# A change to a kernel

A Trainium2 kernel in raw Bass. Each change is traced through the code before it is run; then its result is given, and at the end why.

## The inputs

From the reference program:

~~~python
D_MODEL = 1024
BATCH = 1
SEQ = 128
DEPTH = 1
DEC_BATCH = 1
DEC_SEQ = 1024
PAST_LEN = 128
GRID_W = 64
NH = 4
DK = 128
DV = 256
D_A = NH * DV
CHUNK = 64
POOL_WINDOWS = (2, 4, 8, 16)
POOL_GROUP = 128
D_POOL = POOL_GROUP * len(POOL_WINDOWS)
D_FF = 2816
CONV_W = 3
EPS = 1e-6
IN_SIZES = (NH * DK, NH * DK, D_A, D_A, 2 * NH, 2 * NH, D_POOL, D_MODEL, D_MODEL)
IN_COLS = int(sum(IN_SIZES))
IN_SPLIT_POINTS = [int(s) for s in np.cumsum(IN_SIZES)[:-1]]
kernel_name = 'bidir_mlstm_pool_hybrid_diffusion_step'
_drawn_inputs = setup_inputs
def setup_inputs(seed: int = 0) -> dict:
    key = jax.random.key(seed)
    ks = jax.random.split(key, 32)
    nrm = lambda kk, shape, s: jax.random.normal(kk, shape, jnp.float32) * s
    gain = lambda kk, shape: 1.0 + 0.05 * jax.random.normal(kk, shape, jnp.float32)
    b_i = -1.0 + 0.1 * jax.random.normal(ks[10], (DEPTH, 2 * NH), jnp.float32)
    b_f = jnp.linspace(3.0, 6.0, 2 * NH, dtype=jnp.float32)[None, :] + 0.1 * jax.random.normal(ks[11], (DEPTH, 2 * NH), jnp.float32)
    return {
        'x_prompt': nrm(ks[0], (BATCH, SEQ, D_MODEL), 1.0),
        'x_sample': nrm(ks[1], (DEC_BATCH, DEC_SEQ, D_MODEL), 1.0),
        'state_C': nrm(ks[2], (DEC_BATCH, DEPTH, 2, NH, DK, DV), DK ** -0.5),
        'state_n': nrm(ks[3], (DEC_BATCH, DEPTH, 2, NH, DK), DK ** -0.5),
        'state_m': nrm(ks[4], (DEC_BATCH, DEPTH, 2, NH), 0.5),
        'c': nrm(ks[5], (DEC_BATCH, D_MODEL), 1.0),
        'c_ctx': nrm(ks[6], (D_MODEL,), 1.0),
        'w_ada': nrm(ks[7], (DEPTH, D_MODEL, 6 * D_MODEL), 0.5 * D_MODEL ** -0.5),
        'b_ada': nrm(ks[8], (DEPTH, 6 * D_MODEL), 0.02),
        'g_pre_mix': gain(ks[9], (DEPTH, D_MODEL)),
        'g_post_mix': gain(ks[12], (DEPTH, D_MODEL)),
        'g_pre_ffn': gain(ks[13], (DEPTH, D_MODEL)),
        'g_post_ffn': gain(ks[14], (DEPTH, D_MODEL)),
        'w_in': nrm(ks[15], (DEPTH, D_MODEL, IN_COLS), D_MODEL ** -0.5),
        'b_gates': jnp.concatenate([b_i, b_f], axis=-1),
        'g_head': gain(ks[16], (DEPTH, NH, DV)),
        'w_pool': nrm(ks[17], (DEPTH, len(POOL_WINDOWS), POOL_GROUP, POOL_GROUP), POOL_GROUP ** -0.5),
        'pool_scale': 1.0 + 0.1 * jax.random.normal(ks[18], (DEPTH, D_POOL), jnp.float32),
        'w_br_a': nrm(ks[19], (DEPTH, D_A, D_MODEL), D_A ** -0.5),
        'w_br_b': nrm(ks[20], (DEPTH, D_POOL, D_MODEL), D_POOL ** -0.5),
        'w_out': nrm(ks[21], (DEPTH, D_MODEL, D_MODEL), D_MODEL ** -0.5),
        'w_up': nrm(ks[22], (DEPTH, D_MODEL, 2 * D_FF), D_MODEL ** -0.5),
        'conv_w': nrm(ks[23], (DEPTH, CONV_W, 2 * D_FF), CONV_W ** -0.5),
        'conv_b': nrm(ks[24], (DEPTH, 2 * D_FF), 0.02),
        'w_down': nrm(ks[25], (DEPTH, D_FF, D_MODEL), D_FF ** -0.5),
    }
def setup_inputs(seed=0):
    import zlib
    import numpy as np
    out = dict(_drawn_inputs(seed))
    spreads = {}
    factors = {'state_C': 8.0,
     'state_n': 8.0,
     'state_m': 8.0,
     'g_post_mix': 3.6,
     'g_pre_ffn': 2.813,
     'g_post_ffn': 3.944,
     'g_head': 6.949,
     'conv_b': 7.567,
     'pool_scale': 2.842}
    for name, (base, spread) in spreads.items():
        noise = np.random.default_rng([zlib.crc32(name.encode()), seed]).standard_normal(out[name].shape)
        drawn = base * np.exp(spread * noise) if base else spread * noise
        out[name] = __import__('jax').numpy.asarray(drawn.astype(out[name].dtype))
    for name, factor in factors.items():
        out[name] = (out[name] * factor).astype(out[name].dtype)
    return out
~~~

## The kernel

This version passes the check below. Parts that the changes do not touch are left out, as marked.

~~~python
import numpy as np
import concourse.bass as bass
from concourse import mybir
F32 = mybir.dt.float32
F32R = mybir.dt.float32r
BF16 = mybir.dt.bfloat16
ALU = mybir.AluOpType
ACT = mybir.ActivationFunctionType
P = 128
DM = 1024
KD = DM // P
CTX = 128
LAT = 1024
T = CTX + LAT
NT = T // P
NB = 3
BW = T // NB
TB = BW // P
NH = 4
DK = 128
# ... lines 21 to 28 left out
QSCALE = DK ** -0.5
NEG = -1e30
# ... lines 31 to 39 stand in the diff
    out = np.zeros((P, H_COLS), np.float32)
    out[:, H_ID:H_ID + P] = np.eye(P)
# ... lines 42 to 49 left out
    for g, win in enumerate(WINDOWS):
        for kind, cols in enumerate((CTX, ROW)):
# ... lines 52 to 57 left out
            at = H_POOL + (2 * g + kind) * P
            out[:, at:at + P] = m
# ... lines 60 to 67 stand in the diff
        if h + 1 < NH:
# ... lines 69 to 75 left out
def build(nc, x_prompt, x_sample, state_C, state_n, state_m, c, c_ctx, w_ada, b_ada, g_pre_mix, g_post_mix,
          g_pre_ffn, g_post_ffn, w_in, b_gates, g_head, w_pool, pool_scale, w_br_a, w_br_b, w_out, w_up,
          conv_w, conv_b, w_down, consts, y_prompt, y_sample, new_C, new_n, new_m):
    mains, SEG = plan()
    NM = len(mains)
    POOL_SPLIT = {SEG + NT * (NH - 1) + 5 + n: groups for n, groups in enumerate(((0,), (1,), (2, 3)))}
    NORM_AT = {SEG + NT * (h + 1) + 1: h for h in range(NH - 1)}
    NORM_AT[NM - 1] = NH - 1
    RS = 3
# ... lines 85 to 97 stand in the diff
    for s in range(1, NM):
        raw_items.append(("unit", s))
        if s in ADA_AT:
# ... lines 101 to 103 left out
    raw_of = {it: n for n, it in enumerate(raw_items)}
    N_FF = len(raw_items)
    def raw_n(s):
# ... lines 107 to 112 stand in the diff
    for d in range(KD):
# ... lines 114 to 117 left out
    uses = []
    use_of = {}
    for m, (kind, idx) in enumerate(mains):
        if m in TURN_AT:
            h, j = TURN_AT[m]
            use_of[("hm", 2 * h + j)] = len(uses)
            uses.append("hm")
        use_of[("main", m)] = len(uses)
        uses.append(kind)
# ... lines 127 to 134 stand in the diff
        uses.append("hm")
    Q_P1 = 3 * len(uses)
# ... lines 137 to 144 stand in the diff
        off = base[0] if at is None else at
        if at is None:
            base[0] += (size + 31) // 32 * 32
        return nc.alloc_sbuf_tensor_at(name, shape, dt, offset=off)
    ident = place("ident", [P, P])
    vT = place("vT", [P, NV])
    modT = place("modT", [P, 48, 2])
    condT = place("condT", [P, 2, KD])
    coefA1 = place("coefA1", [P, KD, 2])
# ... lines 154 to 156 left out
    stat = place("stat", [P, 4, NT])
# ... lines 158 to 161 left out
    H_hi = place("H_hi", [P, KD, T], F32R)
    H_lo = place("H_lo", [P, KD, T], F32R)
    ring_hi = place("ring_hi", [P, RS, 1024], F32R)
    ring_lo = place("ring_lo", [P, RS, 1024], F32R)
    raw = place("raw", [P, RS, 1024])
    R = base[0]
    qT, kT, vaug, hm = [None, None], [None, None], [None, None], [None, None]
    for i in range(2):
        base_of_head1 = base[0]
        qT[i] = place(f"qT{i}", [P, T])
        kT[i] = place(f"kT{i}", [P, T])
# ... lines 173 to 178 left out
    stage = [place(f"stage{i}", [P, T]) for i in range(2)]
# ... lines 180 to 187 left out
    AT0 = base[0]
# ... lines 189 to 193 left out
    sel = place("sel", [P, 8, P], F32R)
    ada_part = place("ada_part", [P, 2, P])
    ones = place("ones", [P, 1])
    idbf = place("idbf", [P, P], BF16)
# ... lines 198 to 207 stand in the diff
    gbias = place("gbias", [P, 2], at=ST0 + 4 * T + 512)
    m0t = place("m0t", [P, 1], at=ST0 + 4 * T + 544)
    mprev = place("mprev", [P, NT], at=ST0 + 4 * T + 576)
# ... lines 211 to 238 left out
    ps = nc.alloc_psum_tensor("ps", [P, 8, 512], F32)
    def split_of(s):
# ... lines 241 to 245 left out
        return ring_hi[:, r, :], ring_lo[:, r, :]
    Z = {k: nc.dram_tensor("z_" + k, (n, P, T), F32, kind="Internal").ap()
         for k, n in (("o", 8), ("ga", 8), ("gb", 8), ("hm", 8), ("pool", 4))}
# ... lines 249 to 254 stand in the diff
    ada_mac, ada_summed = S("ada_mac"), S("ada_summed")
    hi_ready, lo_ready, ada_used, ring_read = S("hi_ready"), S("lo_ready"), S("ada_used"), S("ring_read")
    done0, evac0 = S("done0"), S("evac0")
    done1, evac1 = S("done1"), S("evac1")
    done2, evac2 = S("done2"), S("evac2")
# ... lines 260 to 266 stand in the diff
    att_scores, att_exps, att_weights = S("att_scores"), S("att_exps"), S("att_weights")
    att_values, att_outputs, att_state = S("att_values"), S("att_outputs"), S("att_state")
    state_in, new_state_stored, new_m_stored = S("state_in"), S("new_state_stored"), S("new_m_stored")
# ... lines 270 to 312 left out
        for m, (kind, idx) in enumerate(mains):
# ... lines 314 to 322 left out
    for it, w in stage_no.items():
        sem = head_stored[w % 2] if it[0] == "hm" and it[1] < HG else stored[w % 2]
# ... lines 325 to 331 stand in the diff
    SPLIT_AT = [[S_YA + d + 2] for d in range(5)]
    SPLIT_AT += [[S_OUT - 1, S_OUT, S_OUT + 1], [S_OUT + 2, S_OUT + 3], [S_OUT + 4, S_OUT + 5, S_OUT + 6]]
    def gate_rows(pe, coef, cond, n):
# ... lines 335 to 337 left out
        for k in range(KD):
            mm = pe.matmul(ps[:, 6 + k // 4, (k % 4) * P:(k % 4 + 1) * P],
                           coef[:, k, cond:cond + 1].to_broadcast([P, P]), ident[:, :], start=True, stop=True)
        mm.then_inc(gate_bcast_done, 1)
# ... lines 342 to 349 left out
    def free_slot(eng, s):
        if s < RS:
            return
        if s - RS < S_BR:
            eng.wait_ge(done0, unit_done_q(s - RS))
        elif s - RS < S_YA:
            eng.wait_ge(done1, 3 * (s - RS - S_BR + 1))
        elif s < S_OUT:
            eng.wait_ge(done0, 3 * (U_YA + s - RS - S_YA + 1))
        elif s < S_OUT + WO:
            eng.wait_ge(done1, 3 * KD)
        elif s < S_FF:
            eng.wait_ge(done0, 3 * (U_YA + s - S_OUT + 1))
        else:
            eng.wait_ge(ring_read, 1)
# ... lines 365 to 371 stand in the diff
                    src = w_ada[0].rearrange("(k p) c -> p k c", p=P)[:, ks, g * 512:(g + 1) * 512]
                    sp.dma_start(adaw[:, g, ks, :], src).then_inc(ada_in[2 * g + kh], 16)
            def x_load(b):
                if b == 0:
                    sp.dma_start(X0[:, 0, :], x_prompt[0]).then_inc(x_block_in[0], 16)
# ... lines 377 to 386 stand in the diff
                sp.dma_start(vecs[at:at + n, 0, :], v.rearrange("(r p) -> r p", p=P)).then_inc(vectors_in, 16)
# ... lines 388 to 399 stand in the diff
                    prev = raw_items[n - RS]
                    if prev[0] == "ada":
                        sp.wait_ge(ada_summed, prev[1] - ADA0 + 1)
                    else:
                        sp.wait_ge(lo_ready, prev[1] + 1)
# ... lines 405 to 409 left out
                sp.dma_start(dst, src).then_inc(landed[n % RS], 16)
            def ff_load(j, i, src, by_tile):
                n0 = N_FF + j
                sp.wait_ge(lo_ready, lin(S_FF + j - RS + 1, 12, i))
# ... lines 414 to 532 left out
        def _(pe):
            def take0(q):
                if q >= 3:
                    pe.wait_ge(evac0, q - 2)
            def mm3(out, whi, wlo, xhi, xlo, first, last):
                pe.matmul(out, whi, xhi, start=first, stop=False)
                pe.matmul(out, whi, xlo, start=False, stop=False)
                return pe.matmul(out, wlo, xhi, start=False, stop=last)
            def block_product(out, s, b, kt, xhi, xlo, pieces=None):
                r = s % RS
                for k in range(kt):
                    w = slice(k * P, (k + 1) * P)
                    tok = slice(b * BW, (b + 1) * BW)
# ... lines 546 to 555 stand in the diff
                    mm = pe.matmul(ps[:, 0, 400 + cond:401 + cond], ada_part[:, cond, :], ones[:, :], start=True, stop=True)
                mm.then_inc(ada_used, 1)
            def norm_turn(Xt, out, b, k):
                for j in range(TB):
                    mm = pe.transpose(out[:, j * P:(j + 1) * P], Xt[:, b * TB + j, k * P:(k + 1) * P], ident[:, :])
                return mm
            def first_norm(b, k):
                w = b * KD + k
# ... lines 564 to 603 stand in the diff
                    pe.wait_ge(att_weights, e)
                for d, cx in ((0, cf), (1, cb)):
                    tok = slice(cx * P, (cx + 1) * P)
# ... lines 607 to 612 left out
                    mm = pe.transpose(ps[:, 4, 256 + o:256 + o + P], kT[v][:, tok], ident[:, :])
                mm.then_inc(att_scores, 1)
# ... lines 615 to 632 left out
            def turn(one, q0):
                for b in range(NB):
                    take0(q0 + b)
                    for j in range(TB):
                        mm = one(ps[:, b, j * P:(j + 1) * P], b * TB + j)
                    mm.then_inc(done0, 1)
            def hm_turn(h, j):
                pe.wait_ge(hscaled, h + 1)
                turn(lambda o, t: pe.transpose(o, hm[h % 2][:, t, j * P:(j + 1) * P], ident[:, :]),
                     3 * use_of[("hm", 2 * h + j)])
            for m, (kind, idx) in enumerate(mains):
                seg = m - SEG
# ... lines 645 to 651 stand in the diff
                    ada_sum(ADA_AT[m])
                pe.wait_ge(lo_ready, m + 1)
                for b in range(NB):
                    take0(q0 + b)
                    block_product(ps[:, b, 0:BW], m, b, KD, H_hi, H_lo).then_inc(done0, 1)
# ... lines 657 to 661 left out
                for group, step in pool_steps(m):
                    if step == 0:
                        if group == 0:
                            pe.wait_ge(small_in, 16 * 9)
                        pe.wait_ge(evac0, 3 * use_of[("main", m - 1)] + 3)
                        one = lambda o, t: pe.matmul(o, work[group % 2][:, t * P:(t + 1) * P], wpool[:, group, :],
                                                     start=True, stop=True)
                    else:
                        pe.wait_ge(evac0, 3 * use_of[("pool", group, 0)] + 3)
# ... lines 671 to 682 stand in the diff
                    for t in range(NT):
                        mm = pe.transpose(ps[:, 4, t * GR:(t + 1) * GR], Gt[4][0:GR, t * P:(t + 1) * P], ident[0:GR, 0:GR])
                    mm.then_inc(gate_cols_done, 1)
            for d in range(KD):
# ... lines 687 to 690 left out
                pe.wait_ge(lo_ready, s + 1)
# ... lines 692 to 814 left out
        def _(act):
            seq = [0]
            def link(ins):
                seq[0] += 1
                ins.then_inc(act_seq, 1)
                act.wait_ge(act_seq, seq[0])
            def hi_split(s):
                if s >= S_FF:
                    return ff_hi(s - S_FF, None)
                n = raw_n(s)
                w = unit_width(s)
                act.wait_ge(landed[n % RS], 16 * (n // RS + 1))
                free_slot(act, s)
                act.activation(split_of(s)[0][:, 0:w], raw[:, n % RS, 0:w], ACT.Copy).then_inc(hi_ready, 1)
            def ff_hi(j, i):
# ... lines 830 to 834 left out
                else:
                    p = j - RS
                    if p < 4:
                        if p % 2:
                            act.wait_ge(done1, lin(3 * KD + 3 * (p // 2 + 1), 12, i))
                        else:
                            act.wait_ge(done0, lin(Q_FF + 3 * (p // 2 + 1), 12, i))
                        if p >= 2 and i is not None:
                            act.wait_ge(done2, lin(NT, 36, i))
                    else:
                        ch, at = 1 + (p - 4) // 6, (p - 4) % 6
                        if at < 4:
                            f = 2 * ch + at // 2
                            act.wait_ge(done1 if at % 2 else done0, lin((3 * KD if at % 2 else Q_FF) + 3 * (f + 1), 12, i))
# ... lines 849 to 872 stand in the diff
                    ready(b * KD + k)
                    if w - n0 >= slots:
                        act.wait_ge(h_split_done, w - slots + 1)
                    parts = [(0, 0, P), (1, P, BW)] if b == 0 else [(1, 0, BW)]
                    for cond, lo, hi in parts:
                        outs = [tile[:, w % slots, lo:hi]]
                        if b and k % 2:
                            outs.append(H_hi[:, k, b * BW + lo:b * BW + hi])
                        for out in outs:
# ... lines 882 to 890 stand in the diff
                    act.wait_ge(*store_of[staged[w - 2]])
                return w % 2
            def put(item, q_end):
                w = stage_no[item]
                act.wait_ge(evac0, q_end)
                act.dma_start(Z[item[0]][item[1]], stage[w % 2][:, :]).then_inc(stored[w % 2], 16)
            def evac_copy(q0, dst, scale=None, func=ACT.Copy):
                for b in range(NB):
                    act.wait_ge(done0, q0 + b + 1)
# ... lines 900 to 905 left out
            def hm_evac(h, j):
                item = ("hm", 2 * h + j)
                st = stage_slot(item)
                q0 = 3 * use_of[item]
# ... lines 910 to 916 left out
            def hm_norm(h):
                act.wait_ge(att_outputs, 18 * (h + 1))
                for t in range(NT):
# ... lines 920 to 922 left out
                    act.activation(out, hm[h % 2][:, t, :], ACT.Square,
# ... lines 924 to 932 stand in the diff
                    act.wait_ge(o_in[j], 16 * (h + 1))
                    act.activation(work[j][:, :], work[j][:, :], ACT.Sigmoid).then_inc(o_sigmoid, 1)
                hi_split(m + 2)
                q0 = 3 * use_of[("main", m)]
                if m in ADA_AT:
                    j = ADA_AT[m]
# ... lines 939 to 956 stand in the diff
# ... lines 957 to 963 left out
                        act.activation(Et[:, :, :], ps[:, 3, 256:512].rearrange("p (a b) -> p a b", b=P), ACT.Exp).then_inc(att_exps, 1)
# ... lines 965 to 977 left out
                for group, step in pool_steps(m):
# ... lines 979 to 981 left out
                    else:
                        st = stage_slot(("pool", group))
# ... lines 984 to 996 stand in the diff
                            ins = act.activation(dst[:, :, d, :], ps[:, src, 0:NT * GR].rearrange("p (t r) -> p t r", r=GR)
                                                 [:, :, 32 * d:32 * d + NH], f, scale=sc_)
                    ins.then_inc(gate_cols_ready, 1)
                for g in POOL_SPLIT.get(m, ()):
                    act.wait_ge(pooled_in, 64)
                    act.activation(pT_hi[:, g, :], pF[:, g, :], ACT.Copy).then_inc(pooled_hi_done, 1)
# ... lines 1003 to 1097 left out
            for t in range(NT):
                act.wait_ge(evac2, NT + 18 * (NC - 1) + 2 * (t + 1))
                act.activation(ps[:, 0:2, :], acc[:, t, :].rearrange("p (a b) -> p a b", b=512), ACT.Square,
                               accum_out=stat[:, 0, t:t + 1]).then_inc(final_roots, 1)
# ... lines 1102 to 1104 left out
        def _(dve):
            seq = [0]
            def link(ins):
                seq[0] += 1
                ins.then_inc(dve_seq, 1)
                dve.wait_ge(dve_seq, seq[0])
            def sub_hi(out, full, hi):
                return dve.tensor_tensor(out, full, hi.bitcast(F32), ALU.subtract)
            def lo_split(s):
                if s >= S_FF:
                    return ff_lo(s - S_FF, None)
                n, w = raw_n(s), unit_width(s)
                dve.wait_ge(hi_ready, s)
                if s == S_OUT + WO - 1:
                    dve.wait_ge(tile_used, KD + 1 + max(d for d in range(KD) if load_of[("ga", d)] % LS == LS - 1))
                hi, lo = split_of(s)
                sub_hi(lo[:, 0:w], raw[:, n % RS, 0:w], hi[:, 0:w]).then_inc(lo_ready, 1)
            def ff_lo(j, i):
                n0, r = N_FF + j, (S_FF + j) % RS
                dve.wait_ge(hi_ready, lin(S_FF + j, 12, i))
# ... lines 1125 to 1132 stand in the diff
            spread = lambda ap: ap.rearrange("p (k g c) -> p k g c", k=KD, g=4)[:, :, :, 0:4]
            wg4 = wgate[:, :, :].rearrange("p k (g c) -> p k g c", c=4)
            link(dve.tensor_copy(spread(ring_hi[:, 0, :]), wg4))
# ... lines 1136 to 1143 stand in the diff
                tiles = slice(b * TB, (b + 1) * TB)
                dve.wait_ge(x_squares, TB * (b + 1))
                dve.tensor_scalar(stat[:, 1, tiles], stat[:, 0, tiles], 1.0 / DM, EPS, ALU.mult, ALU.add).then_inc(x_roots, 1)
                dve.wait_ge(x_roots, 2 * b + 2)
# ... lines 1148 to 1155 stand in the diff
                    w = n0 + b * KD + k
                    dve.wait_ge(xt_free, w + 1)
                    tok = slice(b * BW, (b + 1) * BW)
# ... lines 1159 to 1175 stand in the diff
                fwd, bwd = slice(0, 4), slice(32, 36)
                dve.tensor_tensor_scan(Gt[3][fwd, :], reset[fwd, :], Gt[1][fwd, :], 0.0, ALU.mult, ALU.add)
                dve.tensor_tensor_scan(Gt[3][bwd, :][:, ::-1], reset[bwd, :][:, ::-1], Gt[1][bwd, :][:, ::-1], 0.0,
                                       ALU.mult, ALU.add)
                for rw, dr in ((fwd, 1), (bwd, -1)):
                    for lo, hi, init in ((0, CTX, 0.0), (CTX, T, m0t[rw, :])):
# ... lines 1182 to 1188 stand in the diff
                dve.tensor_copy(mprev[fwd, 2:NT], m3[fwd, 1:NT - 1, P - 1])
                dve.tensor_copy(mprev[bwd, 1:NT - 1], m3[bwd, 2:NT, 0])
                dve.tensor_tensor(aa, li, bb, ALU.subtract)
                link(dve.tensor_tensor(gg, bb, mm_, ALU.subtract))
                link(dve.tensor_tensor(yy.rearrange("p (t s) -> p t s", s=P), gg.rearrange("p (t s) -> p t s", s=P),
                                       mprev[0:GR, :].unsqueeze(2).to_broadcast([GR, NT, P]), ALU.add))
                dve.wait_ge(pool_seq, 9)
                dve.tensor_copy(GS[0:GR, :], gg)
                link(dve.tensor_copy(YS[0:GR, :], yy))
                sub_hi(GS[64:64 + GR, :], gg, GS[0:GR, :])
                sub_hi(YS[64:64 + GR, :], yy, YS[0:GR, :]).then_inc(gate_rows_ready, 1)
# ... lines 1200 to 1237 left out
            def ada_products(a):
                n = raw_of[("ada", a)]
                dve.wait_ge(landed[n % RS], 16 * (n // RS + 1))
                dve.wait_ge(ada_used, a)
                for k in range(KD):
                    w = raw[:, n % RS, k * P:(k + 1) * P]
                    for cond in range(2):
                        done = (2 * KD - 1) * (a - ADA0) + 2 * k + cond
                        part = ada_part[:, cond, :]
                        if k == 0:
                            ins = dve.tensor_scalar(part, w, condT[:, cond, k:k + 1], None, ALU.mult)
                        else:
                            dve.wait_ge(ada_mac, done - 1)
                            ins = dve.scalar_tensor_tensor(out=part, in0=w, scalar=condT[:, cond, k:k + 1], in1=part,
                                                           op0=ALU.mult, op1=ALU.add)
                        if k == KD - 1 and cond:
                            ins.then_inc(ada_summed, 1)
                        else:
                            ins.then_inc(ada_mac, 1)
            def gate_branch_b(d):
                if d == 4:
                    dve.wait_ge(evac0, Q_P1)
# ... lines 1260 to 1263 left out
                dve.wait_ge(sigmoids_done, sigmoids.index(("gb", d)) + 1)
                for b in range(NB):
# ... lines 1266 to 1282 stand in the diff
                    dve.memset(vaug[1][:, :, DV:VW], 1.0).then_inc(ones_done, 1)
                if m in TURN_AT:
# ... lines 1285 to 1288 left out
                    dve.wait_ge(evac0, 3 * use_of[item] + 3)
                    dve.scalar_tensor_tensor(out=st[:, :], in0=st[:, :], scalar=vT[:, V_GH + item[1]:V_GH + item[1] + 1],
                                             in1=work[j][:, :], op0=ALU.mult, op1=ALU.mult).then_inc(head_staged, 1)
# ... lines 1292 to 1475 left out
~~~

## The check

Each version is built for the chip and then run in the instruction-level simulator with its race detector on. The run must end, and the outputs must be finite and agree with the reference within bounds. A version can fail by a data race, a semaphore race, a deadlock, NaN or inf, wrong values, a read of memory that it has not written, or a refusal by the build. The simulator fills memory that was never written with NaN and refuses most reads of bytes that still belong to an earlier tile.

## Change 1, to the kernel above

~~~diff
--- before.py
+++ after.py
@@ -31,9 +31,9 @@
 CQ, CK, CV, CO = 0, 512, 1024, 2048
 CG, CU, CGA, CGB = 3072, 3088, 3600, 4624
 GR = 36
-V_BADA, V_GPM, V_GQM, V_GPF, V_GQF, V_GH, V_PS, V_C = 0, 48, 56, 64, 72, 80, 88, 92
-V_W0, V_W1, V_W2, V_CB = 108, 152, 196, 240
-NV = 284
+V_BADA, V_GPM, V_GQM, V_GPF, V_GQF, V_GH, V_PS = 0, 48, 56, 64, 72, 80, 88
+V_W0, V_W1, V_W2, V_CB = 92, 136, 180, 224
+NV = 268
 H_ID, H_SEL, H_MASK, H_POOL = 0, 128, 128 + 8 * 128, 128 + 10 * 128
 H_COLS = H_POOL + 8 * 128
 def shape_constants():
@@ -60,8 +60,8 @@
     return out
 def plan():
     rest = [("o", j) for j in range(8)] + [("ga", j) for j in range(8)] + [("gb", j) for j in range(8)]
-    mains = [("gates", 0)] + [("u", g) for g in range(4)]
-    mains += [("v", 0), ("v", 1), ("q", 0), ("k", 0)]
+    mains = [("gates", 0), ("q", 0), ("k", 0)] + [("u", g) for g in range(4)]
+    mains += [("v", 0), ("v", 1)]
     seg_start = len(mains)
     for h in range(NH):
         seg = []
@@ -85,13 +85,14 @@
     LS = 5
     ADA0 = 16
     AG = ADA0 * P // 512
+    RU = 3
     S_BR = NM
     S_YA = S_BR + 8
     S_OUT = S_YA + 8
     S_FF = S_OUT + 8
     n_units = S_FF + 4 + 6 * (NC - 1) + 2
     ADA_AT = {}
-    for s in range(2, NM):
+    for s in range(RU, NM):
         if s - 2 not in NORM_AT and ADA0 + len(ADA_AT) < 48:
             ADA_AT[s] = ADA0 + len(ADA_AT)
     raw_items = []
@@ -107,6 +108,9 @@
         return raw_of[("unit", s)] if s < S_FF else N_FF + s - S_FF
     def pool_steps(m):
         return [(mains[m - 2 + n][1], 1 - n) for n in range(2) if m - 2 + n >= 0 and mains[m - 2 + n][0] == "u"]
+    def v_turns(m):
+        before = [mains[m - 1][1]] if m and mains[m - 1][0] == "v" and m != SEG else []
+        return before + ([mains[m][1]] if m == SEG - 1 else [])
     TURN_AT = {SEG + NT * (h + 1) + (5 if h < NH - 2 else 3) + j: (h, j) for h in range(NH - 1) for j in range(2)}
     HG = 2 * (NH - 1)
     loads = []
@@ -127,8 +131,8 @@
         for group, step in pool_steps(m):
             use_of[("pool", group, step)] = len(uses)
             uses.append("pool")
-        if m and mains[m - 1][0] == "v":
-            use_of[("turn", mains[m - 1][1])] = len(uses)
+        for vi in v_turns(m):
+            use_of[("turn", vi)] = len(uses)
             uses.append("turn")
     for j in range(2):
         use_of[("hm", 2 * (NH - 1) + j)] = len(uses)
@@ -137,8 +141,10 @@
     U_YA = len(uses)
     Q_FF = 3 * (U_YA + 8)
     WO = 5
+    def main_q(m, b):
+        return RU * b + m if m < RU else 3 * use_of[("main", m)] + b
     def unit_done_q(s):
-        return 3 * use_of[("main", s)] + 3
+        return main_q(s, NB - 1) + 1
     base = [(nc.sbuf_base + 63) // 64 * 64]
     def place(name, shape, dt=F32, at=None):
         size = int(np.prod(shape[1:])) * (2 if dt == BF16 else 4)
@@ -198,10 +204,13 @@
     maskbf = place("maskbf", [P, 2, P], BF16)
     assert base[0] <= nc.sbuf_usable_end, (base[0], nc.sbuf_usable_end)
     adaw = place("adaw", [P, AG, KD, 512], at=HH0)
-    ada_row = place("ada_row", [2, AG, 512], at=base_of_head1 + 16 * BW)
+    ada_wide = place("ada_wide", [P, AG // 2, 2, 512], at=base_of_head1 + 16 * BW)
+    sel_raw = place("sel_raw", [P, 8 * P], at=base_of_head1 + 16 * BW + 8192)
     X0 = place("X0", [P, NT, DM], at=R)
-    Gt = [place(f"Gt{r}", [P, T], at=(R if r < 4 else base_of_head1) + (r % 4) * 4 * T) for r in range(8)]
+    Gt = stage + [place(f"Gt{r}", [P, T], at=(R if r < 4 else base_of_head1) + (r % 4) * 4 * T) for r in range(2, 8)]
     vecs = place("vecs", [P, 3, P], at=AT0 + 2048)
+    cvec = place("cvec", [P, P], at=AT0 + 2048 + 1536)
+    squares = place("squares", [P, DM], at=AT0 + 5 * 1024)
     tsc = place("tsc", [P, 4, BW], at=base_of_head1)
     reset = place("reset", [P, T], at=ST0)
     wgate = place("wgate", [P, KD, 16], at=ST0 + 4 * T)
@@ -249,6 +258,7 @@
     x1_dram = nc.dram_tensor("z_x1", (NT, P, DM), F32, kind="Internal").ap()
     S = nc.alloc_semaphore
     ident_in, consts_in, vectors_in, small_in = S("ident_in"), S("consts_in"), S("vectors_in"), S("small_in")
+    cond_in, cond_rows, ada_wide_mac = S("cond_in"), S("cond_rows"), S("ada_wide_mac")
     x_block_in = [S(f"x_block_in{b}") for b in range(NB)]
     ada_in = [S(f"ada_in{j}") for j in range(2 * AG)]
     landed = [S(f"landed{i}") for i in range(RS)]
@@ -260,7 +270,6 @@
     xt_done, xt_free = S("xt_done"), S("xt_free")
     act_seq, dve_seq, pool_seq = S("act_seq"), S("dve_seq"), S("pool_seq")
     vec_done, cond_done, coef1 = S("vec_done"), S("cond_done"), S("coef1")
-    row_done, row_read = S("row_done"), S("row_read")
     x_squares, x_roots, x_scaled, h_split_done = S("x_squares"), S("x_roots"), S("x_scaled"), S("h_split_done")
     log_f_ready, gate_rows_ready = S("log_f_ready"), S("gate_rows_ready")
     gate_cols_done, gate_cols_ready, ones_done = S("gate_cols_done"), S("gate_cols_ready"), S("ones_done")
@@ -325,7 +334,6 @@
         stores[id(sem)] = stores.get(id(sem), 0) + 16
         store_of[it] = (sem, stores[id(sem)])
     staged = list(stage_no)
-    ROW_BANK = (0, 1, 2, 6)
     NORM_AFTER = (2, 5, 8)
     def out_bank(t):
         return 2 if t % 2 else 4
@@ -365,7 +373,6 @@
     with nc.Block() as block:
         @block.sync
         def _(sp):
-            sp.dma_start(ident[:, :], consts[:, H_ID:H_ID + P]).then_inc(ident_in, 16)
             def ada_load(g):
                 for kh in range(2):
                     ks = slice(kh * KD // 2, (kh + 1) * KD // 2)
@@ -377,10 +384,11 @@
                 t0 = max(b * TB, 1)
                 rows = x_sample[0, (t0 - 1) * P:((b + 1) * TB - 1) * P, :]
                 sp.dma_start(X0[:, t0:(b + 1) * TB, :], rows.rearrange("(t p) d -> p t d", p=P)).then_inc(x_block_in[b], 16)
+            ada_load(0)
             x_load(0)
-            ada_load(0)
+            ada_load(1)
             vecA = [b_ada[0], g_pre_mix[0], g_post_mix[0], g_pre_ffn[0], g_post_ffn[0],
-                    g_head[0].rearrange("h v -> (h v)"), pool_scale[0], c_ctx, c[0]]
+                    g_head[0].rearrange("h v -> (h v)"), pool_scale[0]]
             at = 0
             for v in vecA:
                 n = v.shape[0] // P
@@ -388,12 +396,11 @@
                 at += n
             for j, o, v in ((1, 0, conv_w[0, 0]), (1, 44, conv_w[0, 1]), (2, 0, conv_w[0, 2]), (2, 44, conv_b[0])):
                 sp.dma_start(vecs[o:o + 44, j, :], v.rearrange("(r p) -> r p", p=P)).then_inc(vectors_in, 16)
-            for g in range(1, AG):
-                if g == AG - 1:
-                    x_load(1)
-                    x_load(2)
-                ada_load(g)
-            sp.dma_start(stage[1][:, 0:8 * P], consts[:, H_SEL:H_SEL + 8 * P]).then_inc(consts_in, 16)
+            ada_load(2)
+            x_load(1)
+            ada_load(3)
+            x_load(2)
+            sp.dma_start(sel_raw[:, :], consts[:, H_SEL:H_SEL + 8 * P]).then_inc(consts_in, 16)
             sp.dma_start(mask32[:, :], consts[:, H_MASK:H_MASK + 2 * P]).then_inc(consts_in, 16)
             for n, it in enumerate(raw_items):
                 if n >= RS:
@@ -546,10 +553,8 @@
                     mm = mm3(out, ring_hi[:, r, w], ring_lo[:, r, w], xhi[:, k, tok], xlo[:, k, tok], k == 0, k == kt - 1)
                 return mm
             pe.wait_ge(ident_in, 16)
-            pe.wait_ge(vectors_in, 16 * 13)
-            pe.transpose(ps[:, 3, 0:108], vecs[0:108, 0, :], ident[0:108, 0:108])
-            pe.transpose(ps[:, 3, 108:196], vecs[0:88, 1, :], ident[0:88, 0:88])
-            pe.transpose(ps[:, 3, 196:284], vecs[0:88, 2, :], ident[0:88, 0:88]).then_inc(vec_done, 1)
+            pe.wait_ge(cond_in, 32)
+            pe.transpose(ps[:, 2, 0:16], cvec[0:16, :], ident[0:16, 0:16]).then_inc(cond_rows, 1)
             def ada_sum(a):
                 pe.wait_ge(ada_summed, a - ADA0 + 1)
                 for cond in range(2):
@@ -564,40 +569,62 @@
                 if w >= 4:
                     pe.wait_ge(xt_free, w - 3)
                 norm_turn(X0, ps[:, 3 + w % 4, :], b, k).then_inc(xt_done, 1)
+            def ada_direct(g, kh):
+                pe.wait_ge(ada_in[2 * g + kh], 16)
+                for a in range(4 * g, 4 * g + 4):
+                    for k in range(kh * KD // 2, (kh + 1) * KD // 2):
+                        mm = pe.matmul(ps[:, 7, 2 * ADA0 * kh + 2 * a:2 * ADA0 * kh + 2 * a + 2],
+                                       adaw[:, g, k, (a % 4) * P:(a % 4 + 1) * P], condT[:, :, k],
+                                       start=(k % (KD // 2) == 0), stop=(k % (KD // 2) == KD // 2 - 1))
+                return mm
+            def ada_wide_sums(g):
+                pe.wait_ge(ada_wide_mac, 2 * KD * (g // 2 + 1))
+                for a in range(4 * g, 4 * g + 4):
+                    for cond in range(2):
+                        mm = pe.matmul(ps[:, 7, 2 * a + cond:2 * a + cond + 1],
+                                       ada_wide[:, g // 2, cond, (a % 4) * P:(a % 4 + 1) * P], ones[:, :], start=True, stop=True)
+                return mm
             pe.wait_ge(cond_done, 1)
-            for g in range(AG):
-                for k in range(KD):
-                    if k % (KD // 2) == 0:
-                        pe.wait_ge(ada_in[2 * g + k // (KD // 2)], 16)
-                    mm = pe.matmul(ps[0:2, ROW_BANK[g], :], condT[:, :, k], adaw[:, g, k, :], start=(k == 0), stop=(k == KD - 1))
-                mm.then_inc(row_done, 1)
-            for a in range(ADA0):
-                pe.wait_ge(row_read, a // 4 + 1)
-                mm = pe.transpose(ps[:, 7, 2 * a:2 * a + 2], ada_row[:, a // 4, (a % 4) * P:(a % 4 + 1) * P], ident[0:2, 0:2])
-            mm.then_inc(ada_used, ADA0)
+            ada_direct(1, 0)
+            ada_direct(1, 1)
+            pe.wait_ge(vectors_in, 16 * 11)
+            pe.transpose(ps[:, 1, 0:92], vecs[0:92, 0, :], ident[0:92, 0:92])
+            pe.transpose(ps[:, 1, 92:180], vecs[0:88, 1, :], ident[0:88, 0:88])
+            pe.transpose(ps[:, 1, 180:268], vecs[0:88, 2, :], ident[0:88, 0:88]).then_inc(vec_done, 1)
+            pe.wait_ge(pool_seq, 7)
+            ada_wide_sums(0)
             pe.wait_ge(x_scaled, TB)
-            for k in range(KD):
+            for k in range(4):
                 first_norm(0, k)
-            pe.wait_ge(lo_ready, 1)
+            ada_direct(3, 0)
+            ada_wide_sums(2)
+            ada_direct(3, 1).then_inc(ada_used, ADA0)
             for b in range(NB):
-                if b + 1 < NB:
-                    pe.wait_ge(x_scaled, TB * (b + 2))
-                for k in range(KD):
-                    if b + 1 < NB:
-                        first_norm(b + 1, k)
-                    pe.wait_ge(h_split_done, b * KD + k + 1)
-                    w = slice(k * P, (k + 1) * P)
-                    tok = slice(b * BW, (b + 1) * BW)
-                    mm = mm3(ps[:, b, 0:BW], ring_hi[:, 0, w], ring_lo[:, 0, w], H_hi[:, k, tok], H_lo[:, k, tok],
-                             k == 0, k == KD - 1)
-                mm.then_inc(done0, 1)
+                for m in range(RU):
+                    if b == 0:
+                        pe.wait_ge(lo_ready, m + 1)
+                    take0(main_q(m, b))
+                    for k in range(KD):
+                        if b == 0 and m == 0 and k < KD - 4:
+                            first_norm(0, k + 4)
+                        if b + 1 < NB and m and k % 2 == 0:
+                            if m == 1 and k == 0:
+                                pe.wait_ge(x_scaled, TB * (b + 2))
+                            first_norm(b + 1, (m - 1) * KD // 2 + k // 2)
+                        if m == 0:
+                            pe.wait_ge(h_split_done, b * KD + k + 1)
+                        w = slice(k * P, (k + 1) * P)
+                        tok = slice(b * BW, (b + 1) * BW)
+                        mm = mm3(ps[:, m, 0:BW], ring_hi[:, m, w], ring_lo[:, m, w], H_hi[:, k, tok], H_lo[:, k, tok],
+                                 k == 0, k == KD - 1)
+                    mm.then_inc(done0, 1)
             def attention_scores(h, i):
                 e = h * 9 + i
                 cf, cb = (0, 0) if i == 0 else (i, NT - i)
                 v = h % 2
                 if i == 0:
                     mk = mains.index(("k", h))
-                    pe.wait_ge(evac0, 3 * use_of[("main", mk)] + 3)
+                    pe.wait_ge(evac0, unit_done_q(mk))
                     if h == 0:
                         pe.wait_ge(gate_cols_ready, 1)
                 if e:
@@ -645,7 +672,7 @@
                 if m in TURN_AT:
                     hm_turn(*TURN_AT[m])
                 q0 = 3 * use_of[("main", m)]
-                if m == 0:
+                if m < RU:
                     continue
                 take0(q0)
                 if m in ADA_AT:
@@ -671,12 +698,11 @@
                         one = lambda o, t: pe.matmul(o, mixed[group % 2][:, t * P:(t + 1) * P],
                                                      poolM[:, 2 * group + (t > 0), :], start=True, stop=True)
                     turn(one, 3 * use_of[("pool", group, step)])
-                if m and mains[m - 1][0] == "v":
-                    vi = mains[m - 1][1]
-                    pe.wait_ge(evac0, 3 * use_of[("main", m - 1)] + 3)
+                for vi in v_turns(m):
+                    pe.wait_ge(evac0, 3 * use_of[("main", mains.index(("v", vi)))] + 3)
                     turn(lambda o, t: pe.transpose(o, work[vi % 2][:, t * P:(t + 1) * P], ident[:, :]),
                          3 * use_of[("turn", vi)])
-                if m == 2:
+                if m == RU + 1:
                     pe.wait_ge(gate_rows_ready, 1)
                     for t in range(NT):
                         pe.transpose(ps[:, 3, t * GR:(t + 1) * GR], Gt[6][0:GR, t * P:(t + 1) * P], ident[0:GR, 0:GR])
@@ -849,24 +875,22 @@
                         else:
                             act.wait_ge(done2, lin(NT + 18 * ch, 36, i))
                 act.activation(ring_hi[:, r, :], raw[:, n0 % RS, :], ACT.Copy).then_inc(hi_ready, 1)
-            act.wait_ge(vec_done, 2)
-            act.activation(condT[:, :, :], vT[:, V_C:V_C + 16].rearrange("p (c k) -> p c k", c=2), ACT.Silu).then_inc(cond_done, 1)
+            for n, v in enumerate((c_ctx, c[0])):
+                act.dma_start(cvec[n * KD:(n + 1) * KD, :], v.rearrange("(r p) -> r p", p=P)).then_inc(cond_in, 16)
+            act.dma_start(ident[:, :], consts[:, H_ID:H_ID + P]).then_inc(ident_in, 16)
+            act.wait_ge(cond_rows, 1)
+            act.activation(condT[:, :, :], ps[:, 2, 0:16].rearrange("p (c k) -> p c k", c=2), ACT.Silu).then_inc(cond_done, 1)
             def x_stats(b):
                 act.wait_ge(x_block_in[b], 32 if b == 0 else 16)
                 tiles = slice(b * TB, (b + 1) * TB)
                 for t in range(b * TB, (b + 1) * TB):
                     if t:
                         act.wait_ge(x_squares, t)
-                    act.activation(stage[0][:, 0:DM], X0[:, t, :], ACT.Square, accum_out=stat[:, 0, t:t + 1]).then_inc(x_squares, 1)
+                    act.activation(squares[:, :], X0[:, t, :], ACT.Square, accum_out=stat[:, 0, t:t + 1]).then_inc(x_squares, 1)
                 act.wait_ge(x_roots, 2 * b + 1)
                 act.activation(stat[:, 2, tiles], stat[:, 1, tiles], ACT.Sqrt).then_inc(x_roots, 1)
             x_stats(0)
-            for g in range(AG):
-                if g == AG - 1:
-                    x_stats(1)
-                    x_stats(2)
-                act.wait_ge(row_done, g + 1)
-                act.activation(ada_row[:, g, :], ps[0:2, ROW_BANK[g], :], ACT.Copy).then_inc(row_read, 1)
+            x_stats(1)
             def norm_evac(src_of, ready, freed, coefA, sh, n0, tile, slots, b, ks=range(KD)):
                 for k in ks:
                     w = n0 + b * KD + k
@@ -882,9 +906,40 @@
                             ins = act.activation(out, src_of(b * KD + k)[:, lo:hi], ACT.Identity,
                                                  scale=coefA[:, k, cond:cond + 1], bias=modT[:, sh + k, cond:cond + 1])
                     ins.then_inc(freed, 1)
+            def first_evac(b):
+                norm_evac(lambda w: ps[:, 3 + w % 4, :], lambda w: act.wait_ge(xt_done, w + 1), xt_free, coefA1, 0, 0, tsc, 4, b)
+            def ramp_evac(m, b):
+                tok = slice(b * BW, (b + 1) * BW)
+                act.wait_ge(done0, main_q(m, b) + 1)
+                if m == 0:
+                    if b == 0:
+                        act.wait_ge(small_in, 16 * 9)
+                    act.activation(Gt[0][0:GR, tok], ps[0:GR, 0, 0:BW], ACT.Identity, bias=gbias[0:GR, 0:1])
+                    act.activation(Gt[1][0:GR, tok], ps[64:64 + GR, 0, 0:BW], ACT.Identity, bias=gbias[0:GR, 1:2]).then_inc(evac0, 1)
+                elif m == 1:
+                    act.activation(qT[0][:, tok], ps[:, 1, 0:BW], ACT.Copy, scale=QSCALE).then_inc(evac0, 1)
+                else:
+                    act.activation(kT[0][:, tok], ps[:, 2, 0:BW], ACT.Copy, scale=1.0).then_inc(evac0, 1)
             act.wait_ge(coef1, 1)
-            for b in range(NB):
-                norm_evac(lambda w: ps[:, 3 + w % 4, :], lambda w: act.wait_ge(xt_done, w + 1), xt_free, coefA1, 0, 0, tsc, 4, b)
+            first_evac(0)
+            hi_split(1)
+            x_stats(2)
+            hi_split(2)
+            first_evac(1)
+            for m in range(RU):
+                ramp_evac(m, 0)
+            first_evac(2)
+            for m in range(RU):
+                ramp_evac(m, 1)
+            ramp_evac(0, 2)
+            hi_split(3)
+            act.wait_ge(evac0, main_q(0, NB - 1) + 1)
+            link(act.activation(Gt[2][0:GR, :], Gt[1][0:GR, :], ACT.Abs))
+            link(act.activation(Gt[2][0:GR, :], Gt[2][0:GR, :], ACT.Exp, scale=-1.0))
+            act.activation(Gt[2][0:GR, :], Gt[2][0:GR, :], ACT.Ln, bias=1.0).then_inc(log_f_ready, 1)
+            ramp_evac(1, 2)
+            hi_split(4)
+            ramp_evac(2, 2)
             def stage_slot(item):
                 w = stage_no[item]
                 if w >= 2:
@@ -924,9 +979,10 @@
                                    accum_out=hstat[:, 0, t:t + 1]).then_inc(head_squares, 1)
                 act.wait_ge(head_roots, 2 * h + 1)
                 act.activation(hstat[:, 1, :], hstat[:, 0, :], ACT.Sqrt).then_inc(head_roots, 1)
-            hi_split(1)
             for m, (kind, idx) in enumerate(mains):
                 seg = m - SEG
+                if m < RU:
+                    continue
                 if m in TURN_AT:
                     h, j = TURN_AT[m]
                     hm_evac(h, j)
@@ -939,18 +995,6 @@
                     act.wait_ge(ada_used, j + 1)
                     act.wait_ge(done0, q0 + 1)
                     act.activation(modT[:, j, :], ps[:, 0, 400:402], ACT.Identity, bias=vT[:, V_BADA + j:V_BADA + j + 1])
-                if kind == "gates":
-                    act.wait_ge(small_in, 16 * 9)
-                    for b in range(NB):
-                        tok = slice(b * BW, (b + 1) * BW)
-                        act.wait_ge(done0, q0 + b + 1)
-                        act.activation(Gt[0][0:GR, tok], ps[0:GR, b, 0:BW], ACT.Identity, bias=gbias[0:GR, 0:1])
-                        act.activation(Gt[1][0:GR, tok], ps[64:64 + GR, b, 0:BW], ACT.Identity, bias=gbias[0:GR, 1:2]).then_inc(evac0, 1)
-                    act.wait_ge(evac0, q0 + 3)
-                    link(act.activation(Gt[2][0:GR, :], Gt[1][0:GR, :], ACT.Abs))
-                    link(act.activation(Gt[2][0:GR, :], Gt[2][0:GR, :], ACT.Exp, scale=-1.0))
-                    act.activation(Gt[2][0:GR, :], Gt[2][0:GR, :], ACT.Ln, bias=1.0).then_inc(log_f_ready, 1)
-                    continue
                 if seg >= 0:
                     def exps():
                         h, i = seg // 9, seg % 9
@@ -984,13 +1028,12 @@
                         evac_copy(q1, lambda b: stage[st][:, b * BW:(b + 1) * BW], scale=vT[:, V_PS + group:V_PS + group + 1],
                                   func=ACT.Identity)
                         put(("pool", group), q1 + 3)
-                if m and mains[m - 1][0] == "v":
-                    vi = mains[m - 1][1]
+                for vi in v_turns(m):
                     q1 = 3 * use_of[("turn", vi)]
                     if vi == 0:
                         act.wait_ge(new_m_stored, 32)
                     evac_copy(q1, lambda b: vaug[(vi // 2) % 2][:, b * TB:(b + 1) * TB, (vi % 2) * P:(vi % 2 + 1) * P])
-                if m == 2:
+                if m == RU + 1:
                     act.wait_ge(gate_cols_done, 1)
                     for src, dst, f, sc_ in ((3, a_tok, ACT.Copy, 1.0), (4, en_tok, ACT.Exp, -1.0)):
                         for d in range(2):
@@ -1125,8 +1168,23 @@
                 sub_hi(ring_lo[:, r, :], raw[:, n0 % RS, :], ring_hi[:, r, :]).then_inc(lo_ready, 1)
             def rows(col, n):
                 return vT[:, col:col + n].unsqueeze(2).to_broadcast([P, n, 2])
-            dve.wait_ge(vec_done, 1)
-            dve.tensor_copy(vT[:, :], ps[:, 3, 0:NV]).then_inc(vec_done, 1)
+            def ada_group(g):
+                n = g // 2
+                for k in range(KD):
+                    if k % (KD // 2) == 0:
+                        dve.wait_ge(ada_in[2 * g + k // (KD // 2)], 16)
+                    for cond in range(2):
+                        done = 2 * KD * n + 2 * k + cond
+                        part = ada_wide[:, n, cond, :]
+                        if k == 0:
+                            ins = dve.tensor_scalar(part, adaw[:, g, k, :], condT[:, cond, k:k + 1], None, ALU.mult)
+                        else:
+                            dve.wait_ge(ada_wide_mac, done - 1)
+                            ins = dve.scalar_tensor_tensor(out=part, in0=adaw[:, g, k, :], scalar=condT[:, cond, k:k + 1], in1=part,
+                                                           op0=ALU.mult, op1=ALU.add)
+                        ins.then_inc(ada_wide_mac, 1)
+            dve.wait_ge(cond_done, 1)
+            ada_group(0)
             dve.wait_ge(small_in, 16 * 9)
             dve.memset(ring_hi[:, 0, :].bitcast(F32), 0.0)
             link(dve.memset(ring_lo[:, 0, :].bitcast(F32), 0.0))
@@ -1136,8 +1194,12 @@
             sub_hi(spread(ring_lo[:, 0, :]), wg4, spread(ring_hi[:, 0, :])).then_inc(lo_ready, 1)
             def first_coef():
                 dve.wait_ge(ada_used, ADA0)
-                link(dve.tensor_tensor(modT[:, 0:ADA0, :], ps[:, 7, 0:2 * ADA0].rearrange("p (a b) -> p a b", b=2),
-                                       rows(V_BADA, ADA0), ALU.add))
+                ada_ps = ps[:, 7, 0:4 * ADA0].rearrange("p (a b) -> p a b", b=2)
+                link(dve.tensor_tensor(modT[:, 0:ADA0, :], ada_ps[:, 0:ADA0, :], rows(V_BADA, ADA0), ALU.add))
+                for g in (1, 3):
+                    ins = dve.tensor_tensor(modT[:, 4 * g:4 * g + 4, :], ada_ps[:, ADA0 + 4 * g:ADA0 + 4 * g + 4, :],
+                                            modT[:, 4 * g:4 * g + 4, :], ALU.add)
+                link(ins)
                 dve.scalar_tensor_tensor(out=coefA1[:, :, :], in0=modT[:, 8:16, :], scalar=1.0, in1=rows(V_GPM, KD),
                                          op0=ALU.add, op1=ALU.mult).then_inc(coef1, 1)
             def scale_x(b):
@@ -1148,8 +1210,11 @@
                 link(dve.reciprocal(stat[:, 3, tiles], stat[:, 2, tiles]))
                 for t in range(b * TB, (b + 1) * TB):
                     dve.tensor_scalar(X0[:, t, :], X0[:, t, :], stat[:, 3, t:t + 1], None, ALU.mult).then_inc(x_scaled, 1)
-            for b in range(NB):
-                scale_x(b)
+            scale_x(0)
+            dve.wait_ge(vec_done, 1)
+            dve.tensor_copy(vT[:, :], ps[:, 1, 0:NV]).then_inc(vec_done, 1)
+            ada_group(2)
+            scale_x(1)
             first_coef()
             def norm_split(n0, tile, slots, b, ks=range(KD)):
                 for k in ks:
@@ -1159,17 +1224,22 @@
                     if b == 0 or k % 2 == 0:
                         link(dve.tensor_copy(H_hi[:, k, tok], tile[:, w % slots, :]))
                     sub_hi(H_lo[:, k, tok], tile[:, w % slots, :], H_hi[:, k, tok]).then_inc(h_split_done, 1)
-            for b in range(NB):
-                norm_split(0, tsc, 4, b)
+            norm_split(0, tsc, 4, 0)
+            lo_split(1)
+            scale_x(2)
+            lo_split(2)
+            norm_split(0, tsc, 4, 1)
+            norm_split(0, tsc, 4, 2)
             dve.wait_ge(consts_in, 32)
             dve.tensor_copy(idbf[:, :], ident[:, :])
             dve.tensor_copy(maskbf[:, :, :], mask32[:, :].rearrange("p (a b) -> p a b", b=P))
-            dve.tensor_copy(sel[:, :, :], stage[1][:, 0:8 * P].rearrange("p (a b) -> p a b", b=P))
+            dve.tensor_copy(sel[:, :, :], sel_raw[:, :].rearrange("p (a b) -> p a b", b=P))
             def gates():
                 dve.memset(Gt[3][0:GR, :], 0.0)
                 dve.wait_ge(h_split_done, 24)
                 link(dve.memset(Gt[4][0:GR, :], 0.0))
-                ada_products(ADA_AT[2])
+                ada_products(ADA_AT[RU])
+                lo_split(3)
                 dve.wait_ge(log_f_ready, 1)
                 li, lf, bb, mm_, gg, aa, yy = (Gt[r][0:GR, :] for r in (0, 1, 3, 4, 5, 6, 7))
                 link(dve.scalar_tensor_tensor(out=lf, in0=lf, scalar=0.0, in1=Gt[2][0:GR, :], op0=ALU.min, op1=ALU.subtract))
@@ -1182,7 +1252,7 @@
                         a = [Gt[r][rw, lo:hi] if dr == 1 else Gt[r][rw, lo:hi][:, ::-1] for r in (4, 1, 0)]
                         ins = dve.tensor_tensor_scan(a[0], a[1], a[2], init, ALU.add, ALU.max)
                 link(ins)
-                lo_split(3)
+                lo_split(4)
                 m3 = Gt[4][0:GR, :].rearrange("p (t s) -> p t s", s=P)
                 dve.tensor_copy(mprev[fwd, 1:2], m0t[fwd, :])
                 dve.tensor_copy(mprev[bwd, NT - 1:NT], m0t[bwd, :])
@@ -1266,17 +1336,15 @@
                     tok = slice(b * BW, (b + 1) * BW)
                     dve.wait_ge(done1, 3 * d + b + 1)
                     dve.tensor_tensor(mixF[:, d, tok], ps[:, 3 + b, 0:BW], tiles[:, wb, tok], ALU.mult).then_inc(evac1, 1)
-            lo_split(1)
+            gates()
             for m, (kind, idx) in enumerate(mains):
                 seg = m - SEG
-                if m == 0:
-                    lo_split(2)
-                    gates()
-                elif m > 1:
-                    if m + 1 in ADA_AT:
-                        ada_products(ADA_AT[m + 1])
-                    lo_split(m + 2)
-                if m == SEG - 4:
+                if m < RU:
+                    continue
+                if m + 1 in ADA_AT:
+                    ada_products(ADA_AT[m + 1])
+                lo_split(m + 2)
+                if m == SEG - 3:
                     dve.wait_ge(gate_cols_ready, 1)
                     dve.wait_ge(new_m_stored, 32)
                     dve.memset(vaug[0][:, :, DV:VW], 1.0)
~~~

### Trace

1. Hunks in order.
 - V_ constants: V_C dropped, NV 268.
 - `plan`: mains become gates, q, k, u0..u3, v0, v1; SEG stays 9.
 - `RU = 3`; ADA_AT starts at s=3; `v_turns`; `main_q`.
 - Placement: `ada_wide`, `sel_raw`, `cvec`, `squares`; Gt[0] and Gt[1] become `stage`.
 - Semaphores: cond_in, cond_rows and ada_wide_mac added; row_done and row_read removed.
 - SP: new load order, no ident, no c vectors, sel into `sel_raw`.
 - PE: condition transpose into bank 2, vectors into bank 1, ada sums in bank 7, ramp over banks 0..2.
 - ACT: its own small DMAs, the order of x_stats, evacs and splits, `ramp_evac`, v_turns, gate columns at m=4.
 - DVE: `ada_group`, three-part `first_coef`, new order, `gates()` before the loop, memset at SEG-3.

2. Vector rows. b_ada 48 + 4×8 + g_head 8 + pool_scale 4 = 92. The conv rows are 88 and 88, so columns run 92, 180, 268 = NV. The DMAs number 7+4 = 11, which matches `16 * 11`. The condition rows are c_ctx 0..7 and c 8..15, as `(c k)` needs; two DMAs give 32. This agrees.

3. Is condT ready for each reader? PE waits `ident_in, 16` and `cond_in, 32`; ACT waits `cond_rows, 1`; PE and DVE wait `cond_done, 1`. Bank 2 is next written for unit k, long after that read.

4. Bank 7. `ada_direct(1,0)` writes columns 8..15 and `ada_direct(1,1)` writes 40..47. For each a, four consecutive k matmuls accumulate with start on the first. The Trainium skill says that a start clears the bits of the whole bank but keeps data, so a finished neighbour survives, and no group is open when another starts. `ada_wide_sums` matmuls each start and stop. `first_coef` reads columns 0..31, all written (groups 0 and 2 wide, 1 and 3 first half), then adds 40..47 and 56..63. The wait `ada_used, ADA0` follows the last matmul. Only the g=3 add is linked, but coefA1 reads rows 8..15, which that link covers. Rows 4..7 are read by ACT after coef1, which a later DVE instruction in the same FIFO raises. No gap.

5. ada_wide_mac. For n=0, k=1, cond=0: done=2, wait 1, which is the k=0 cond=0 product. For n=1, k=7, cond=1: done=31, wait 30, the matching earlier product. PE waits 16, then 32. `ones` is guarded by `pool_seq, 7`; the pool's lines are left out.

6. Overlays. `adaw` is 65536 bytes at HH0, which appears to lie under H_hi/H_lo. First H writes follow coef1, which follows `ada_used` and all of DVE's own groups. `ada_wide` occupies 6144..14336 past base_of_head1, after tsc's 6144. `sel_raw` is 14336..18432, inside Gt[7]. DVE copies sel before `gates()`, and PE's ada_wide reads precede ada_used, so Gt[5..7] come later. `squares` and `cvec` sit past AT0; its tiles are left out.

7. Does the early qT/kT evacuation destroy X0? qT[0] is R..R+4608 and kT[0] reaches R+9216, inside X0 tiles 0..2 (tile 3 begins at R+12288). `ramp_evac(1,0)` waits done0 2, and PE issued all transposes of block 0 before the m=0 product ended. Gt[2], R+9216..13824, touches tiles 2 and 3, but Abs follows done0 7, after every first_norm. Gt[3] is memset once DVE has passed xt_free 24. Those closures hold.

8. Ramp semaphores. main_q is 3b+m, so bank = q%3 = m. take0(3) waits evac0 1, take0(8) waits 6, take0(9) at m=3 waits 7. ACT evacuates in the order 0..8. Done counts match: (0,2) waits 7, (1,2) 8, (2,2) 9.

9. Does the ramp deadlock? PE issues first_norm(0,0..3), then ada 3 and wide 2. DVE runs scale_x(0), vT, ada_group(2), scale_x(1), then first_coef. ACT's x_stats(1) waits x_roots 3 from scale_x(1); none of this waits on coef1.
 In b=0, m=0, first_norm(0,4) needs xt_free 1, from first_evac(0) after coef1. For m=1, lo_ready 2 needs hi_split(1), issued after first_evac(0). DVE then runs scale_x(2), whose squares come from x_stats(2) straight after hi_split(1). m=2 needs lo_ready 3: hi_split(2), then lo_split(2).
 first_norm(1,0..3) has w=8..11 and needs xt_free 5..8, already reached; w=12 needs 9 from first_evac(1). In b=1, w=16..19 need 13..16, and w=20 needs 17, from first_evac(2) after ramp_evac(2,0). take0(4) needs evac0 2 and take0(5) needs 3, both before first_evac(2). No cycle appears.

10. Splits and raw ring. The printed append puts unit s first; the ada append itself is left out, taken to follow it: u1, u2, u3, ada16, u4, ada17. ada16 waits lo_ready 2, u4 waits 3. hi_split(3) needs done0 7 and hi_split(4) needs 8; each ACT position has already waited for it. DVE's ada_products(16) needs ada_used 16; lo_split(3) waits hi_ready 3, raised before Abs. ada17 waits ada_used 17 from PE at m=3. The chain advances. Starting at s=3 still leaves enough slots for 32 adas in about 42 units.

11. Gt[0] and Gt[1] are now `stage`. Could staged pool output overwrite gates that DVE still reads? u0 is main 3; its step 1 falls at m=5. At m=4 ACT waits gate_cols_done, which PE raises after `gate_rows_ready`, DVE's final gate instruction. The stage write at m=5 is thus later. The old sel load into stage[1] and squares into stage[0] are gone.

12. v turns. m=8 yields [0, 1]; m=9 yields []. The uses order is main, pool, turn 0, turn 1, the same on PE and ACT. PE waits evac0 of main 8 before turn 1, and ACT evacuates main 8 before the turns. Group 3 of pool reads work[1] at m=7, before v1's evacuation at m=8. vaug memsets at m=6 wait gate_cols_ready, given at m=4, and new_m_stored.

13. Removed waits. ACT no longer waits vec_done 2, but it reads vT only after coef1, which follows the vT copy on DVE. DVE's ident copy follows xt_free, behind PE's ident_in wait. Bank 1 reuse needs lo_ready 2, after DVE's copy.

14. Forecast: no fault is found in the printed lines. The riskiest access is the gate rows in `stage`, closed by `act.wait_ge(gate_cols_done, 1)` at m=4. What stays open is `squares` past AT0 and the meaning of pool_seq 7; a race there would be the likeliest failure. A pass is expected.

Verdict before the run: it passes the check (chance of passing: 72 in 100).

### Result

The version passed the check. It also gave the right result on a Trainium2 chip.

## Why change 1 passed

A near version failed with a data race:

~~~text
PsumBankConflict: PSUM bank conflict (core 0): DVE READ(ps) and the earlier PE WRITE(ps) both use PSUM bank 7, partitions 0-31, and nothing orders them: the earlier instruction is PE instruction #44 and engine DVE is only synchronized with PE instructions through #36.
Prior Instruction I-825 :  PE Matmult out=[dt.float32@ps_set+3591:[[4096, 128], [1, 1]]] in=[dt.float32@ones_91_set:[[1, 128], [1, 1]], dt.float32@ada_wide_95_set+896:[[2048, 128], [1, 128]]] start_tensor_calc=True stop_tensor_calc=True tile_size=(128, 128) tile_position=(0, 0) 
[cut]
~~~

From that version to this one:

~~~diff
--- before.py
+++ after.py
@@ -555,5 +555,5 @@
             pe.wait_ge(ident_in, 16)
             pe.wait_ge(cond_in, 32)
-            pe.transpose(ps[:, 7, 448:464], cvec[0:16, :], ident[0:16, 0:16]).then_inc(cond_rows, 1)
+            pe.transpose(ps[:, 2, 0:16], cvec[0:16, :], ident[0:16, 0:16]).then_inc(cond_rows, 1)
             def ada_sum(a):
                 pe.wait_ge(ada_summed, a - ADA0 + 1)
@@ -589,7 +589,7 @@
             ada_direct(1, 1)
             pe.wait_ge(vectors_in, 16 * 11)
-            pe.transpose(ps[:, 7, 128:220], vecs[0:92, 0, :], ident[0:92, 0:92])
-            pe.transpose(ps[:, 7, 220:308], vecs[0:88, 1, :], ident[0:88, 0:88])
-            pe.transpose(ps[:, 7, 308:396], vecs[0:88, 2, :], ident[0:88, 0:88]).then_inc(vec_done, 1)
+            pe.transpose(ps[:, 1, 0:92], vecs[0:92, 0, :], ident[0:92, 0:92])
+            pe.transpose(ps[:, 1, 92:180], vecs[0:88, 1, :], ident[0:88, 0:88])
+            pe.transpose(ps[:, 1, 180:268], vecs[0:88, 2, :], ident[0:88, 0:88]).then_inc(vec_done, 1)
             pe.wait_ge(pool_seq, 7)
             ada_wide_sums(0)
@@ -880,5 +880,5 @@
             act.dma_start(ident[:, :], consts[:, H_ID:H_ID + P]).then_inc(ident_in, 16)
             act.wait_ge(cond_rows, 1)
-            act.activation(condT[:, :, :], ps[:, 7, 448:464].rearrange("p (c k) -> p c k", c=2), ACT.Silu).then_inc(cond_done, 1)
+            act.activation(condT[:, :, :], ps[:, 2, 0:16].rearrange("p (c k) -> p c k", c=2), ACT.Silu).then_inc(cond_done, 1)
             def x_stats(b):
                 act.wait_ge(x_block_in[b], 32 if b == 0 else 16)
@@ -1213,5 +1213,5 @@
             scale_x(0)
             dve.wait_ge(vec_done, 1)
-            dve.tensor_copy(vT[:, :], ps[:, 7, 128:128 + NV]).then_inc(vec_done, 1)
+            dve.tensor_copy(vT[:, :], ps[:, 1, 0:NV]).then_inc(vec_done, 1)
             ada_group(2)
             scale_x(1)
~~~

The weakest place is DVE's copy of the vector rows, `dve.tensor_copy(vT[:, :], ps[:, 1, 0:NV])`. It waits only for `vec_done` 1, while PE goes on: once `pool_seq` 7 and `ada_wide_mac` 16 are met it runs `ada_wide_sums(0)` into bank 7. Nothing orders those eight matmuls with the copy. Placing the transposes in bank 1 keeps it right. Bank 1's next writer is unit 1, behind `pe.wait_ge(lo_ready, m + 1)` = 2, which DVE raises in `lo_split(1)`, after the copy.

The near version put the rows at `ps[:, 7, 128:220]` onward and copied from `ps[:, 7, 128:128 + NV]`. The message fits exactly: PE #36 is the third vector transpose (1 + 32 + 3) and #44 the eighth wide sum; offset 3591 is 7·512 + 7, that is a = 3, cond = 1. The message does not name the DVE read; it is that copy by the sync point #36. Columns differ, yet the rule counts bank and partitions: the message states it, and the Trainium skill's PSUM page says disjoint columns of one bank × quadrant still collide. The condition rows' move was not needed for this: `cond_done` already ordered them. The near version on a chip: not run.

The trace in hindsight. Steps 4 and 13 together decided it: bank 7 is read only after `ada_used`, and "Bank 1 reuse needs lo_ready 2, after DVE's copy." Neither says why the rows may not share bank 7 with the wide sums, and step 14 ranks the gate rows in `stage` as riskiest, which is not where the near version broke. Recounted: 92 rows, 11 DMAs, columns 40..47 and 56..63, `ada_wide_mac` 16 and 32, `adaw` 65536 bytes, evac0 1, 6, 7. Steps 6, 10 and 14 rest partly on left-out lines (tiles past AT0, HH0, the ada append); step 5 on the unseen `pool_seq` 7. The simulator's pass found no race at `squares`, and `ones` was written in time; the chip run gave right values.

To carry over. When a setup result moves to a PSUM bank, list every PE write to that bank until the other engine's read is known to be done: disjoint columns do not help, and a semaphore raised before those writes orders only what came earlier.
